# A change to a kernel

A Trainium2 kernel in raw Bass. Each change is traced through the code before it is run; then its result is given, and at the end why.

## The inputs

From the reference program:

~~~python
D_MODEL = 1024
BATCH = 1
SEQ = 256
DEPTH = 2
DEC_BATCH = 8
DEC_SEQ = 4
PAST_LEN = 2048
PAGE_SIZE = 128
RET_HEADS = 8
RET_DK = 64
RET_DV = 128
GLA_HEADS = 4
GLA_DK = 128
GLA_DV = 256
GLA_GATE_RANK = 16
GLA_GATE_NORM = 16.0
RWKV_HEADS = 16
RWKV_HD = 64
RWKV_W = RWKV_HEADS * RWKV_HD
RWKV_DECAY_RANK = 64
RWKV_A_RANK = 64
RWKV_GATE_RANK = 128
RWKV_GN_EPS = 64e-5
D_FF = 2816
N_EXPERTS = 8
TOP_K = 2
N_BRANCH = 3
CHUNK = 64
ROPE_BASE = 10000.0
EPS = 1e-6
RET_PROJ = 2 * RET_HEADS * RET_DK + 2 * RET_HEADS * RET_DV
GLA_PROJ = 2 * GLA_HEADS * GLA_DK + 2 * GLA_HEADS * GLA_DV + GLA_GATE_RANK
RWKV_PROJ = 3 * RWKV_W + RWKV_DECAY_RANK + RWKV_A_RANK + RWKV_GATE_RANK
MERGE_COLS = N_BRANCH * D_MODEL
IN_COLS = RET_PROJ + GLA_PROJ + RWKV_PROJ + MERGE_COLS
kernel_name = 'hybrid_retention_rwkv7_gla_decoder_step'
~~~

The reference program's inputs, by name, type and shape:

~~~text
x_prompt: float32 [1, 256, 1024]
x_sample: float32 [8, 4, 1024]
state_ret: float32 [2, 8, 8, 64, 128]
state_gla: float32 [2, 8, 4, 128, 256]
state_rwkv: float32 [2, 8, 16, 64, 64]
state_shift: float32 [2, 8, 3328]
norm_mix: float32 [2, 1024]
norm_ffn: float32 [2, 1024]
w_in: float32 [2, 1024, 12560]
gla_gk_up: float32 [2, 16, 512]
gla_gk_bias: float32 [2, 512]
gla_norm_w: float32 [2, 256]
rwkv_mu: float32 [2, 3328]
rwkv_w0: float32 [2, 1024]
rwkv_w_up: float32 [2, 64, 1024]
rwkv_a0: float32 [2, 1024]
rwkv_a_up: float32 [2, 64, 1024]
rwkv_g_up: float32 [2, 128, 1024]
rwkv_kk_scale: float32 [2, 1024]
rwkv_ka: float32 [2, 1024]
rwkv_rk: float32 [2, 16, 64]
rwkv_ln_w: float32 [2, 1024]
rwkv_ln_b: float32 [2, 1024]
w_branch: float32 [2, 3, 1024, 1024]
w_out: float32 [2, 1024, 1024]
ffn_w1: float32 [1, 1024, 2816]
ffn_w3: float32 [1, 1024, 2816]
ffn_w2: float32 [1, 2816, 1024]
moe_router: float32 [1, 1024, 8]
moe_w1: float32 [1, 8, 1024, 2816]
moe_w3: float32 [1, 8, 1024, 2816]
moe_w2: float32 [1, 8, 2816, 1024]
norm_final: float32 [1024]
~~~

## The kernel

This version passes the check below. Parts that the changes do not touch are left out, as marked.

~~~python
from contextlib import ExitStack, contextmanager
import numpy as np
import concourse.bass as bass
from concourse import mybir
F32 = mybir.dt.float32
U32 = mybir.dt.uint32
U8 = mybir.dt.uint8
ALU = mybir.AluOpType
ACT = mybir.ActivationFunctionType
D = 1024
DEPTH = 2
NP = 256
# ... lines 13 to 27 left out
CAP = 96
# ... lines 29 to 36 left out
S_RET, S_GLA, S_RW, S_SIDE, S_RW_OUT, S_OUT = range(6)
# ... lines 38 to 130 left out
class Signals:
    def __init__(self, nc, phase):
        self.nc, self.phase, self.sems = nc, phase, {}
    def __call__(self, name):
        if name not in self.sems:
            self.sems[name] = self.nc.alloc_semaphore(name=f"{self.phase}_{name}")
        return self.sems[name]
@contextmanager
def phase(nc, name):
    with nc.cleanup_on_exit():
        sig = Signals(nc, name)
        with nc.Block() as block:
            yield block, sig
# ... lines 144 to 148 left out
def build(nc, xT_in, w_mix, w_lora, w_rank, w_gkup, vec_in, vecf_in, router_in, w_ff, s_ret, s_gla, s_rw,
# ... lines 150 to 168 left out
    work = sb("work", [128, WORK])
# ... lines 170 to 247 left out
        before = STREAM[p - 1][1] if p else 0
# ... lines 249 to 280 left out
    def mix_row(dve, sig, n, row, step, mu, out):
# ... lines 282 to 287 left out
        nc.vector.scalar_tensor_tensor(
# ... lines 289 to 291 left out
            op0=ALU.mult, op1=ALU.add).then_inc(sig("mixed"), 1)
# ... lines 293 to 295 left out
    def retention(nc, block, sig, layer, projected):
# ... lines 297 to 331 left out
        def _(pe):
            pe.wait_ge(projected("bank_free"), 3 * RING)
            with pe.Fori(0, PAIRS) as i:
                gla = Between([(lambda j=j: (pe.wait_ge(sig("evac"), i * 6 + j + 1), slab_arrived(pe, S_GLA, i, j)),
# ... lines 336 to 340 left out
                gla(KT)
# ... lines 342 to 348 left out
                gla(KT)
# ... lines 350 to 362 left out
                gla(KT)
# ... lines 364 to 376 left out
                gla(2)
# ... lines 378 to 384 left out
                gla(2)
# ... lines 386 to 391 left out
                gla(4)
# ... lines 393 to 403 left out
                gla(KT)
# ... lines 405 to 409 left out
                gla(KT)
# ... lines 411 to 490 left out
                nc.vector.tensor_tensor(c1, o, rs, ALU.mult).then_inc(sig("on"), 1)
# ... lines 492 to 495 left out
    def gated_linear(nc, block, sig, layer):
# ... lines 497 to 548 left out
        def _(pe):
            mm, transpose = nc.tensor.matmul, nc.tensor.transpose
            rw = Between([(lambda n=n: (pe.wait_ge(sig("row"), n + 1), slab_arrived(pe, S_RW, n // 6, n % 6)),
# ... lines 552 to 620 left out
            for i in range(GLA_H):
                for L in range(NL):
                    scores(i, L)
                    rw(4)
# ... lines 625 to 633 left out
                rw(4)
                output(i, 1)
                rw(4)
                sample_states(i)
                rw(8)
            square_sum(GLA_H - 1)
        @block.scalar
        def _(act):
# ... lines 642 to 655 left out
            def rw_row(i, j):
                act.wait_ge(slab_done, i * 6 + (slabs_before(layer, S_RW) + j + 1))
                act.wait_ge(sig("mixed"), i * 6 + j + 1)
# ... lines 659 to 711 left out
        def _(dve):
# ... lines 713 to 788 left out
            grant(dve, sig("mixed"), sig("step"), by=2)
# ... lines 790 to 823 left out
    def rwkv(nc, block, sig, layer):
# ... lines 825 to 841 left out
        MT, Sm, Qe, S = w(3, CH), w(3, CH), w(3, CH), w(4, CH)
# ... lines 843 to 1403 left out
                dve.sem_inc(sig("S"), 1)
# ... lines 1405 to 1483 left out
    def mix_out(nc, block, sig, layer, delta):
# ... lines 1485 to 1508 left out
        def _(pe):
            for n in range(2 * RING):
# ... lines 1511 to 1515 left out
                for k in range(KT):
                    if n == 1:
                        pe.wait_ge(delta("y"), k + 1)
# ... lines 1519 to 1521 left out
            for s in range(RING):
                slab_arrived(pe, S_OUT, 0, s)
                if s >= 3:
                    pe.wait_ge(sig("mixed"), s - 2)
# ... lines 1526 to 1533 left out
            if dense:
# ... lines 1535 to 1545 left out
                for m in range(KT):
                    if m >= 2:
                        pe.wait_ge(sig("mixed"), KT + m - 1)
# ... lines 1549 to 1555 left out
        def _(act):
            ac = nc.scalar.activation
            def square(n):
                act.wait_ge(sig("mixed"), n + 1)
# ... lines 1560 to 1583 left out
        def _(dve):
            tt, stt = nc.vector.tensor_tensor, nc.vector.scalar_tensor_tensor
            def add_slab(n, src):
                tt(xT[:, n % KT, :], xT[:, n % KT, :], src, ALU.add).then_inc(sig("mixed"), 1)
# ... lines 1588 to 1623 left out
    def project_in(nc, block, sig, layer):
# ... lines 1625 to 1689 left out
            ac, cp = nc.scalar.activation, ACT.Copy
            def evacuate(n, func=cp):
                act.wait_ge(slab_done, slabs_before(layer, S_RET) + n + 1)
                ac(proj[:, n, :], bank[n % 4][:, 0:T], func).then_inc(sig("bank_free"), 1)
            nc.scalar.preload_act_table_set("natural_log_exp_and_others")
            if first:
                for k in range(KT):
                    act.wait_ge(sig(f"x{k // 2 * 2}"), 16)
                    if k >= 2:
                        act.wait_ge(sig("added_square"), k - 1)
                    ac(sq[:, k % 2, :], xT[:, k, :], ACT.Square).then_inc(sig("square"), 1)
            act.wait_ge(sig("sum"), 1)
            ac(lnv, SUM[:, 0:T], ACT.Ln, scale=1.0 / D, bias=eps).then_inc(sig("lnv"), 1)
            act.wait_ge(sig("lnv"), 1)
            ac(rs, lnv, ACT.Exp, scale=-0.5).then_inc(sig("rs"), 1)
            act.wait_ge(sig("gk_ps"), 1)
            ac(gk[0:GLA_RANK], GK[0:GLA_RANK, 0:T], cp).then_inc(sig("gk"), 1)
            act.wait_ge(sig("shift"), 16)
            act.wait_ge(sig("zero_col"), 1)
            for s in range(NLORA):
                act.wait_ge(sig("lora_ps"), s + 1)
                fill_row(row, kept, 24 + s, s, LORA[s]).then_inc(sig("row"), 1)
            evacuate(0)
            evacuate(1)
            act.wait_ge(sig("z_ps"), 1)
            for h in range(GLA_H):
                last = ac(z[:, h, :], Z[h][:, 0:T], ACT.Identity, bias=vec[:, V_GKB + h:V_GKB + h + 1])
            last.then_inc(sig("z"), 1)
            evacuate(2)
            evacuate(3)
            act.wait_ge(sig("neg"), 1)
            ac(neg, neg, ACT.Exp).then_inc(sig("ez"), 1)
            evacuate(4)
            act.wait_ge(sig("ez"), 1)
            ac(neg, neg, ACT.Ln, bias=1.0).then_inc(sig("lnz"), 1)
            for n in range(5, 2 * RING):
                evacuate(n)
            for n in range(2 * RING, 3 * RING):
                evacuate(n, ACT.Silu)
            nc.scalar.preload_act_table_set("natural_log_exp_and_others")
        @block.vector
        def _(dve):
            tt, stt, ts = nc.vector.tensor_tensor, nc.vector.scalar_tensor_tensor, nc.vector.tensor_scalar
            def mix(s):
                dve.wait_ge(sig("row"), s + 1)
                mix_row(dve, sig, s, row[:, s], step[:, s], vec[:, V_MU + 24 + s:V_MU + 25 + s], lora[:, s, :])
            nc.vector.memset(row[:, :, 0:1], 0.0).then_inc(sig("zero_col"), 1)
            if first:
                for k in range(KT):
                    dve.wait_ge(sig("square"), k + 1)
                    if k == 0:
                        nc.vector.tensor_copy(sqacc, sq[:, 0, :]).then_inc(sig("added_square"), 1)
                    else:
                        dve.wait_ge(sig("added_square"), k)
                        tt(sqacc, sqacc, sq[:, k % 2, :], ALU.add).then_inc(sig("added_square"), 1)
                    dve.wait_ge(sig("added_square"), k + 1)
                    dve.sem_inc(sig("squares"), 1)
                dve.wait_ge(sig("vec"), 16)
            else:
                dve.sem_inc(sig("squares"), KT)
            dve.wait_ge(sig("rs"), 1)
            for k in range(KT):
                stt(out=hT[:, k, :], in0=xT[:, k, :], scalar=vec[:, V_MIX + k:V_MIX + k + 1], in1=rs, op0=ALU.mult,
                    op1=ALU.mult).then_inc(sig("normed"), 1)
            for s in range(NLORA):
                mix(s)
            dve.wait_ge(sig("z"), 1)
            stt(out=neg, in0=z, scalar=-1.0, in1=z, op0=ALU.mult, op1=ALU.min).then_inc(sig("neg"), 1)
            ts(la, z, 0.0, None, ALU.min).then_inc(sig("minz"), 1)
            dve.wait_ge(sig("minz"), 1)
            dve.wait_ge(sig("lnz"), 1)
            tt(la, la, neg, ALU.subtract).then_inc(sig("ls"), 1)
            dve.wait_ge(sig("ls"), 1)
            ts(la, la, 1.0 / 16.0, None, ALU.mult).then_inc(sig("la"), 1)
            dve.wait_ge(sig("la"), 1)
            if first:
                dve.wait_ge(sig("table"), 16)
            for h in range(GLA_H):
                nc.vector.tensor_tensor_scan(kept.cum[:, h, :], cst("keep"), la[:, h, :], 0.0, ALU.mult, ALU.add)
            if first:
# ... lines 1770 to 1783 stand in the diff
                w = Work()
                htok, slot, gate2 = w(3, D), w(2, 3), w(2, 3)
                lg, best = w(3, NE), w(3, NE)
                pick = w(3, NE).bitcast(U32)
                idx, hot, member, pos = w(3, NE), w(2, 3, NE), w(3, NE), w(3, NE)
                ex, den = w(3, 1), w(3, 1)
                count, npass, more, end, first = w(NE), w(NE), w(NE), w(NE), w(NE)
                over = w(3, NE)
                before, ctlf = w(MAXP, NE), w(MAXP + 1)
                @block.tensor
                def _(pe):
                    for i, (a, n) in enumerate(TILES):
                        for k in range(KT):
                            mm = nc.tensor.matmul(bank[0][0:n, NE * i:NE * i + NE], hT[:, k, a:a + n],
                                                  router[:, k, :], start=(k == 0), stop=(k == KT - 1))
                    mm.then_inc(sig("logits"), 1)
                    for i, (a, n) in enumerate(TILES):
                        for k in range(KT):
                            mm = nc.tensor.transpose(bank[2 + 2 * i + k // 4][0:n, 128 * (k % 4):128 * (k % 4) + 128],
                                                     hT[:, k, a:a + n], ident)
                        mm.then_inc(sig("htok_ps"), 1)
                    pe.wait_ge(sig("member"), 1)
                    for i in range(3):
                        for j in range(i + 1):
                            nc.tensor.matmul(bank[1][:, NE * i:NE * i + NE], ones if j < i else cst("strict"),
                                             member[:, j, :], start=(j == 0), stop=(j == i))
                    for j in range(3):
                        mm = nc.tensor.matmul(bank[1][:, 3 * NE:4 * NE], ones, member[:, j, :],
                                              start=(j == 0), stop=(j == 2))
                    mm.then_inc(sig("rank"), 1)
                @block.scalar
                def _(act):
                    for i, (a, n) in enumerate(TILES):
                        act.wait_ge(sig("htok_ps"), i + 1)
                        for b in range(2):
                            ins = nc.scalar.activation(htok[0:n, i, 512 * b:512 * b + 512],
                                                       bank[2 + 2 * i + b][0:n, :], ACT.Copy)
                    ins.then_inc(sig("htok"), 1)
                    act.wait_ge(sig("dif"), 1)
                    nc.scalar.activation(ex, ex, ACT.Exp).then_inc(sig("exp"), 1)
                    act.wait_ge(sig("htok"), 1)
                @block.vector
                def _(dve):
                    tt, ts, stt = nc.vector.tensor_tensor, nc.vector.tensor_scalar, nc.vector.scalar_tensor_tensor
                    def then(ins, name):
                        ins.then_inc(sig(name), 1)
                        dve.wait_ge(sig(name), 1)
                    nc.vector.memset(htok[32:64, 2, :], 0.0)
                    nc.vector.memset(htok[64:128, 2, :], 0.0)
                    then(nc.vector.memset(lg, 0.0), "lg0")
                    dve.wait_ge(sig("logits"), 1)
                    for i, (a, n) in enumerate(TILES):
                        ins = nc.vector.tensor_copy(lg[0:n, i, :], bank[0][0:n, NE * i:NE * i + NE])
                    then(ins, "lg")
                    for i in range(3):
                        ins = nc.vector.max(best[:, i, :], lg[:, i, :])
                    then(ins, "best")
                    for i in range(3):
                        ins = nc.vector.max_index(pick[:, i, :], best[:, i, :], lg[:, i, :])
                    tt(ex, best[:, :, 1:2], best[:, :, 0:1], ALU.subtract).then_inc(sig("dif"), 1)
                    dve.wait_ge(sig("dif"), 1)
                    then(nc.vector.tensor_copy(idx, pick), "idx")
                    for i in range(3):
                        for c in range(2):
                            ins = ts(hot[:, c, i, :], cst("iota8"), idx[:, i, c:c + 1], cst("valid")[:, i:i + 1],
                                     ALU.is_equal, ALU.mult)
                    then(ins, "hot")
                    tt(member, hot[:, 0], hot[:, 1], ALU.add).then_inc(sig("member"), 1)
                    dve.wait_ge(sig("exp"), 1)
                    then(ts(den, ex, 1.0, None, ALU.add), "den")
                    then(nc.vector.reciprocal(gate2[:, 0, :], den[:, :, 0]), "p1")
                    tt(gate2[:, 1, :], gate2[:, 0, :], ex[:, :, 0], ALU.mult).then_inc(sig("gates"), 1)
                    dve.wait_ge(sig("rank"), 1)
                    nc.vector.tensor_copy(pos, bank[1][:, 0:3 * NE].rearrange("p (i e) -> p i e", i=3))
                    then(nc.vector.tensor_copy(count, bank[1][:, 3 * NE:4 * NE]), "count")
                    then(ts(npass, count, float(CAP), None, ALU.is_gt), "n1")
                    for c in range(2, -(-T // CAP)):
                        then(ts(more, count, float(CAP * c), None, ALU.is_gt), f"more{c}")
                        then(tt(npass, npass, more, ALU.add), f"n{c}")
                    then(nc.vector.tensor_tensor_scan(end, cst("ones")[:, 0:NE], npass, 0.0, ALU.mult, ALU.add), "end")
# ... lines 1864 to 1881 left out
            with phase(nc, f"ff{layer}") as (block, sig):
# ... lines 1883 to 1885 left out
                gather, gated = w(3, CAP), w(3, CAP)
# ... lines 1887 to 1921 left out
                def _(pe):
# ... lines 1923 to 1956 left out
                    def scatter_matrix(p):
                        pe.wait_ge(sig("oT"), count(p, KT, 2))
                        pe.wait_ge(sig("picked"), count(p, 1, 1))
                        for i, (a, n) in enumerate(TILES):
                            last = nc.tensor.transpose(SC[0:CAP, a:a + n], gated[0:n, i, :], ident[0:n, 0:n])
# ... lines 1962 to 2038 left out
                def _(dve):
# ... lines 2040 to 2044 left out
                    def chosen(n):
                        dve.wait_ge(sig("pick"), n * 6)
                        tt(gather, pick[:, 0, 0], pick[:, 1, 0], ALU.add)
                        tt(gated, pick[:, 0, 1], pick[:, 1, 1], ALU.add)
# ... lines 2049 to 2084 left out
    with phase(nc, "final") as (block, sig):
# ... lines 2086 to 2200 left out
~~~

## The check

Each version is built for the chip and then run in the instruction-level simulator with its race detector on. The run must end, and the outputs must be finite and agree with the reference within bounds. A version can fail by a data race, a semaphore race, a deadlock, NaN or inf, wrong values, a read of memory that it has not written, or a refusal by the build. The simulator fills memory that was never written with NaN and refuses most reads of bytes that still belong to an earlier tile. The race detector takes semaphore waits and drains, with what follows from them, as order. Queue order serves between TensorE's matmuls and transposes, except in the row-tile case below; on another engine it does not order a compute instruction's write after an earlier compute instruction's read, whatever the distance. It also counts as data races, when nothing orders them, two engines on one PSUM bank and 32-partition quadrant, reads included; two matmuls from different row tiles of one tiling mode into one bank and quadrant; and two Pool instructions in which different Q7 cores both read or both write the same 16 partitions, the cores being counted from each operand's start partition. A wait on an engine's compute instruction covers its earlier compute instructions. Most reads of SBUF or PSUM bytes last written under another tensor's name are refused, padding included.

## Change 1, to the kernel above

~~~diff
--- before.py
+++ after.py
@@ -1770,14 +1770,14 @@
                 dve.wait_ge(sig("masks"), 16)
                 nc.vector.tensor_copy(masks[:, :], masks32)
     for layer in range(DEPTH):
-        with phase(nc, f"in{layer}") as (block, sig):
-            project_in(nc, block, sig, layer)
-            retention(nc, block, Signals(nc, f"ret{layer}"), layer, sig)
-        with phase(nc, f"gla{layer}") as (block, sig):
-            gated_linear(nc, block, sig, layer)
-        with phase(nc, f"rw{layer}") as (block, sig):
-            rwkv(nc, block, sig, layer)
-            mix_out(nc, block, Signals(nc, f"mix{layer}"), layer, sig)
+        with phase(nc, f"in{layer}") as (block, projected):
+            project_in(nc, block, projected, layer)
+            retention(nc, block, Signals(nc, f"ret{layer}"), layer, projected)
+        with phase(nc, f"gla{layer}") as (block, gated):
+            delta, mixed = Signals(nc, f"rw{layer}"), Signals(nc, f"mix{layer}")
+            gated_linear(nc, block, gated, layer)
+            rwkv(nc, block, delta, layer)
+            mix_out(nc, block, mixed, layer, delta)
         if layer > 0:
             TILES = ((0, 128), (128, 128), (256, 32))
             with phase(nc, f"route{layer}") as (block, sig):
~~~

### Trace

1. There is one hunk, inside the layer loop of `build`.
 - First pair: the yielded name `sig` of phase `in{layer}` becomes `projected`. The calls get the same objects and no instruction moves.
 - Second group: `with phase(nc, f"rw{layer}") as (block, sig):` is removed. `rwkv` and `mix_out` now trace into the block of phase `gla{layer}`.
 - New names: `gated` (signals of the gla phase), `delta = Signals(nc, f"rw{layer}")` and `mixed = Signals(nc, f"mix{layer}")`.
 - Touched: the block boundary between `gated_linear` and `rwkv`, the point where the gla semaphores are cleaned up, and, through the merged queues, the `work` tensor, the PSUM banks and the mixed rows. No shape or index changes.

2. The rename in the first phase. Before, `project_in(nc, block, sig, layer)` and `retention(..., layer, sig)` received one `Signals`; now both receive `projected`. Inside `retention` that object was already the parameter `projected`, used by `pe.wait_ge(projected("bank_free"), 3 * RING)`. Semaphore names still begin with `in{layer}_`. Nothing changes for either layer, so this place is closed.

3. Names in Python. Could `gated` collide with the later `gather, gated = w(3, CAP), w(3, CAP)`? Each layer's gla phase assigns `gated` before the ff phase reassigns it. `scatter_matrix` and `chosen` read it while the ff phase is traced, after that reassignment. On layer 1 the gla phase rebinds it to a `Signals` before the ff phase rebinds it to a work slice. `delta` and `mixed` are bound before use. Printed code shows no reader that would see a wrong object.

4. Semaphore names and lifetime. `Signals.__call__` allocates `f"{self.phase}_{name}"` on first use. The name `mixed` occurs in both `gated_linear` and `mix_out`, but as `gla0_mixed` and `mix0_mixed`, so they are separate semaphores. The rwkv ones are still `rw0_...`, and `mix_out` waits `pe.wait_ge(delta("y"), k + 1)` on the same `delta` that `rwkv` increments. No wait of one function is met by an increment of another through a shared name. The phase now holds three functions' semaphores at once against the 256 on the core, of which some are reserved; the rwkv names stand mostly in the left-out lines, so the total cannot be formed. Nothing visible shows that it exceeds what the core has left.

5. Two or more functions in one block. `project_in` and `retention` already do this with `@block.tensor`, `@block.scalar` and `@block.vector`, so the engine programs follow each other: after the change PE runs gla, then rwkv, then mix_out, and likewise for ACT and DVE. Issue order on each engine is kept. What goes is whatever joined the engines at the end of the gla block. The Trainium skill says that the engines run in parallel and synchronize only through semaphores, so an order between, say, ACT's last gla instruction and DVE's first rwkv instruction now needs a wait.

6. Which waits replace the boundary? `retention`, the function that follows another in a shared block, takes an extra argument, `projected`, and opens its PE program with `pe.wait_ge(projected("bank_free"), 3 * RING)`, which holds PE until all evacuations by ACT are done. `mix_out` takes `delta` in the same way. `rwkv` is defined as `def rwkv(nc, block, sig, layer)` and is called as `rwkv(nc, block, delta, layer)`. It gets no handle to `gated`, and its `sig` is the fresh `rw{layer}` set. `gated_linear(nc, block, sig, layer)` gets no handle to `delta` either, so it cannot increment anything that rwkv's `sig` waits on. The one printed semaphore outside a phase set is `slab_done`, which counts weight slabs and not gla results or reads.

7. Does rwkv consume things that gla produces? In the gla phase PE runs `rw = Between(...)`, whose items wait on `sig("row")` and `slab_arrived(pe, S_RW, n // 6, n % 6)`. ACT has `rw_row(i, j)`, which waits for `sig("mixed")` at `i * 6 + j + 1`. DVE grants by `grant(dve, sig("mixed"), sig("step"), by=2)`. So the rwkv projection rows, n = 0 upward, six per group i, are computed and mixed during gla. The mix is the `scalar_tensor_tensor` with `.then_inc(sig("mixed"), 1)`, on DVE, completing on `gla{layer}_mixed`. Any PE or ACT read of those rows in rwkv needs a wait after that increment. Formerly the block end stood there; now an `rw{layer}` semaphore would have to carry it. DVE's own queue does not serve as such an order either: the Trainium skill warns that a Vector read after a Vector write without a semaphore can see stale data.

8. Does rwkv write over memory that gla still uses? `work = sb("work", [128, WORK])` is one arena. `MT, Sm, Qe, S = w(3, CH), w(3, CH), w(3, CH), w(4, CH)` in `rwkv` cuts slices from a `w`; the route phase builds its own with `w = Work()`, so each phase appears to restart the arena. The gla body's slices are in left-out lines, so an exact byte overlap cannot be written down. With one arena sized `WORK` per phase, reuse of gla's slices is the natural reading. A rwkv write by ACT into a slice that DVE still reads for the last gla head would have no semaphore edge.

9. PSUM at the seam. The last PE work of gla is, for i = GLA_H - 1 = 3, `output(i, 1)`, `rw(4)`, `sample_states(i)`, `rw(8)`, then `square_sum(GLA_H - 1)`. ACT and DVE must still evacuate those results. PE next issues rwkv's first matmuls or transposes into some of the eight banks. Inside gla each bank reuse is guarded by gla semaphores; at the seam rwkv has no handle to those. Eight banks for three functions leave little chance of disjoint use. The Trainium skill states that two engines on one bank and quadrant collide, and the check counts it as a race.

10. Could the seam close transitively? It would if every engine's first rwkv access followed a `rw{layer}` increment from an engine that had already joined all gla completions. A wait on an engine's compute instruction covers its earlier compute instructions, so such a DVE increment early in rwkv would cover DVE's gla tail, and earlier waits of DVE would cover part of the others. That order needs every conflicting rwkv access (on PE, ACT, DVE or the DMA queues) to come behind such a chain. rwkv was written for a start behind a block end, and neither signature passes a signal to make the chain deliberate. The opening lines of rwkv are left out, so this remains possible but unsupported.

11. Deadlock? Engine orders are preserved and no wait value changes. `mix_out` after `rwkv` has the same arrangement as before. In the printed lines no wait was moved ahead of its increment, so no cycle appears. NaN or wrong values would come only through the unordered accesses.

12. Weighing. The rename and the names are harmless. The removed boundary carried the order from gla to rwkv for the mixed rows, the work arena and the PSUM banks, and no signal replaces it, unlike the two other merged pairs. The first fault to expect is an unordered pair around the gla tail and the rwkv head, reported as a data race. Semaphore exhaustion at build is a lesser possibility, and a lucky transitive order is the residual chance of a pass.

Verdict before the run: it fails with a data race (chance of passing: 8 in 100).

### Result

The version failed with a data race.

~~~text
RaceCondition: Single-core race (core 0)
WRITE(work) without proper synchronization with prior op READ(work) that updates gla0_stored to 144, but this WRITE only waited on gla0_stored >= 96 since its last clear or decrement (16 increments before that are not counted). The prior op is SDMA packets on HWDGE queue of SP (qSPDynamicHW) engines 0,1,2,3,4,5,6,7,8,9,10,11,12,13,14,15 (#113 on engine 0).
Prior Instruction I-1235 :  SP DMACopy wait:S[gla0_row]>=26 out=[dt.float32@shift_out_set:[[234, 128], [1, 234]]] in=[dt.float32@work_set+1360:[[16032, 128], [1, 234]]] queue=qSPDynamicHW mode=Copy oob_is_err=True cce_op=AluOpType.bypass single_packet=False ant_dge_precooked=True  update:S[gla0_stored]+=16
Current Instruction I-6443 : DVE Memset out=[dt.float32@work_set+1376:[[16032, 128], [336, 2], [1, 48]]] mode=Const constant=0 
~~~

## Why change 1 failed

Another version passed the same check. Against the failing version:

~~~diff
--- before.py
+++ after.py
@@ -1773,11 +1773,11 @@
         with phase(nc, f"in{layer}") as (block, projected):
             project_in(nc, block, projected, layer)
             retention(nc, block, Signals(nc, f"ret{layer}"), layer, projected)
-        with phase(nc, f"gla{layer}") as (block, gated):
-            delta, mixed = Signals(nc, f"rw{layer}"), Signals(nc, f"mix{layer}")
-            gated_linear(nc, block, gated, layer)
+        with phase(nc, f"gla{layer}") as (block, sig):
+            gated_linear(nc, block, sig, layer)
+        with phase(nc, f"rw{layer}") as (block, delta):
             rwkv(nc, block, delta, layer)
-            mix_out(nc, block, mixed, layer, delta)
+            mix_out(nc, block, Signals(nc, f"mix{layer}"), layer, delta)
         if layer > 0:
             TILES = ((0, 128), (128, 128), (256, 32))
             with phase(nc, f"route{layer}") as (block, sig):
~~~

The change drops the block boundary between `gated_linear` and `rwkv`: with `with phase(nc, f"rw{layer}") as (block, sig):` gone, DVE runs from gla's tail straight into rwkv's head.

The message shows the pair. I-1235, an SP DMA, reads `work` to store rows to `shift_out`: 234 elements per partition from offset 1360, so 1360 to 1593. I-6443, a DVE memset, writes two blocks of 48 at step 336 from 1376: 1376 to 1423 and 1712 to 1759. The first block lies inside the DMA's source.

The DMA takes `gla0_stored` to 144. DVE's history covers only `gla0_stored` >= 96, so three increments of 16 are missing (96 to 144). The memset itself carries no wait. I-6443 is likely rwkv's first clearing of its slices of `work`; its source line is not printed.

The repair's `with phase(nc, f"rw{layer}") as (block, delta):` puts the block end back before rwkv; standing behind SP's own wait for `stored`, it orders the stores before the memset. That is a cure. The deciding rule is the message's and the check's: an engine's write needs a wait, or what follows from one, covering an SP DMA's earlier read of the same bytes.

A chip could be harmed: the Trainium skill says engines synchronize only through semaphores and a DMA has landed only at its full count, so the store could pick up zeros. Not run on a chip.

The trace in hindsight. Steps 6 and 8 decided it: no handle passes from gla to rwkv, and one `work` arena is reused. Step 8 looked at a slice that "DVE still reads"; the reported reader is an SP DMA and the writer DVE. Step 8's overlap rested on left-out lines and on natural reading; the message settles it, with 1376 to 1423 inside 1360 to 1593. Step 10's transitive order is refuted for this pair. Step 9's bank collisions and step 7's mixed rows remain not run, as the check stopped first; the passing version restores the boundary there too. Step 4's semaphore total did not stop the build.

To carry over. When two phases that reuse one scratch tensor are merged into one block, check that the second's first writes wait for the first's last readers, DMA stores included.
